# A change to a kernel

A Trainium2 kernel in raw Bass. Each change is traced through the code before it is run; then its result is given, and at the end why.

## The inputs

From the reference program:

~~~python
D_MODEL = 1024
BATCH = 1
SEQ = 256
DEPTH = 1
MLA_HEADS = 8
QK_NOPE_DIM = 64
QK_ROPE_DIM = 32
QK_HEAD_DIM = QK_NOPE_DIM + QK_ROPE_DIM
V_HEAD_DIM = 64
Q_LORA_RANK = 256
KV_LORA_RANK = 128
ROPE_THETA = 10000.0
Q_BLOCK = 128
MLA_OUT = MLA_HEADS * V_HEAD_DIM
MLA_IN = Q_LORA_RANK + KV_LORA_RANK + QK_ROPE_DIM
RWKV_HEADS = 8
RWKV_HEAD_DIM = 64
RWKV_DIM = RWKV_HEADS * RWKV_HEAD_DIM
DECAY_LORA = 64
ICLR_LORA = 64
VRES_LORA = 32
GATE_LORA = 128
RWKV_GN_EPS = 64e-5
RWKV_IN = 3 * RWKV_DIM + DECAY_LORA + ICLR_LORA + GATE_LORA
N_IN = MLA_IN + RWKV_IN
MIX_DIM = MLA_OUT + RWKV_DIM
N_EXPERTS = 32
TOP_K = 4
D_FF_EXPERT = D_MODEL
SWIGLU_LIMIT = 7.0
SWIGLU_ALPHA = 1.702
EXPERT_BLOCK = 128
DEEPNORM_ALPHA = (2 * DEPTH) ** 0.25
DEEPNORM_BETA = (8 * DEPTH) ** -0.25
LN_EPS = 1e-5
RMS_EPS = 1e-6
DEPTH_2 = 2
D_MIX = D_MODEL
HEAD_DIM = 64
FOX_WIDTH = D_MIX // 4
DIL_WIDTH = D_MIX // 4
HGRN_WIDTH = D_MIX // 2
FOX_HEADS = FOX_WIDTH // HEAD_DIM
HGRN_EXPAND = 128
def setup_inputs(seed=0):
    out = dict(first_inputs(seed))
    for name, value in second_inputs(seed + 1).items():
        if name != "x":
            out[name + "_2"] = value
    return out
def setup_inputs(seed=0):
    import zlib
    import numpy as np
    out = dict(_drawn_inputs(seed))
    spreads = {}
    factors = {'q_norm_g': 3.226,
     'kv_norm_g': 3.079,
     'mla_out_g': 2.913,
     'rwkv_w2': 4.918,
     'rwkv_a2': 3.145,
     'rwkv_k_k': 5.948,
     'rwkv_k_a': 5.257,
     'rwkv_gn_g': 4.098,
     'rwkv_gn_b': 4.517,
     'router_b': 3.451,
     'exp_b1': 7.83,
     'exp_b2': 5.177,
     'ffn1_norm_2': 4.718,
     'mix_norm_2': 4.033,
     'hgrn_lower_bounds_2': 32.443,
     'hgrn_out_norm_2': 24.764,
     'ffn2_norm_2': 5.658,
     'final_norm_2': 8.212}
    for name, (base, spread) in spreads.items():
        noise = np.random.default_rng([zlib.crc32(name.encode()), seed]).standard_normal(out[name].shape)
        drawn = base * np.exp(spread * noise) if base else spread * noise
        out[name] = jnp.asarray(drawn.astype(out[name].dtype))
    for name, factor in factors.items():
        out[name] = (out[name] * factor).astype(out[name].dtype)
    return out
~~~

## The kernel

This version passes the check below. Parts that the changes do not touch are left out, as marked.

~~~python
from contextlib import ExitStack
import numpy as np
import concourse.bass as bass
from concourse import mybir
ALU = mybir.AluOpType
ACT = mybir.ActivationFunctionType
F32 = mybir.dt.float32
F32R = mybir.dt.float32r
I32 = mybir.dt.int32
U8 = mybir.dt.uint8
AX_X = mybir.AxisListType.X
P = 128
T = 256
# ... lines 14 to 17 left out
HEADS = 8
# ... lines 19 to 21 left out
RW = 512
HP = RW // P
RWT = 14
CH = 64
NCH = T // CH
EXP_M05 = float(np.exp(-0.5))
# ... lines 28 to 36 left out
RING = 12
RING2 = 4
SLOT = 2048
ADA_UNITS, IN_UNITS = 24, 8
WO_SLOTS = (11, 8, 9)
EXPERT_UNITS = 12
FFN_UNITS, MIX_UNITS, WOUT_UNITS = 33, 14, 4
LAYER_UNITS = 2 * FFN_UNITS + MIX_UNITS + WOUT_UNITS
ADA_THIRD = ADA_UNITS // 3
ORDER = ([("ada0", n, n) for n in range(ADA_THIRD)] + [("in", n, (8 + n) % RING) for n in range(IN_UNITS)]
         + [("ada1", n, (n + 4) % 8) for n in range(ADA_THIRD)] + [("ada2", n, (n + 4) % 8) for n in range(ADA_THIRD)]
         + [("wo", n, slot) for n, slot in enumerate(WO_SLOTS)])
UNIT = {(kind, n): u for u, (kind, n, _) in enumerate(ORDER)}
SLOT_OF = [slot for _, _, slot in ORDER]
U_EXP = len(ORDER)
SCRATCH = 8
# ... lines 53 to 66 left out
def shape_constants():
    i = np.arange(P)
    f = np.float32
    base, rwkv = {}, {}
# ... lines 71 to 108 left out
    row, col = i[:, None] % CH, np.arange(CH)[None]
# ... lines 110 to 115 left out
    rwkv["no_start"] = np.tile((np.arange(HP * T) % CH != 0), (P, 1))
# ... lines 117 to 121 left out
    at, where = 0, {}
    for name, a in parts.items():
        where[name] = (at, a.shape[1])
# ... lines 125 to 136 left out
    at, out = base, {}
# ... lines 138 to 147 left out
        self.engine, self.sem, self.own, self.count = engine, sem, own, {}
    def tell(self, ins, name):
        self.count[name] = self.count.get(name, 0) + 1
        ins.then_inc(self.sem(name), 1)
    def step(self, ins, name=None):
        name = name or self.own
        self.tell(ins, name)
        self.engine.wait_ge(self.sem(name), self.count[name])
# ... lines 156 to 164 left out
    def sem(self, name):
        return self.pool[self.names.setdefault(name, len(self.names))]
# ... lines 167 to 173 left out
def build(nc, A, out, stop=None):
    with ExitStack() as ctx:
        names = {}
        def sb(name, shape, dt=F32, where=ctx, align=32):
            names[name] = names.get(name, 0) + 1
            if names[name] > 1:
                name = f"{name}_{names[name]}"
            return where.enter_context(nc.sbuf_tensor(name, shape, dt, align_bytes=align))
        xT = sb("xT", [P, DC, T])
        hT = sb("hT", [P, DC, T])
# ... lines 184 to 187 left out
        ring = sb("ring", [P, RING, SLOT], where=to_experts, align=1024)
        bank = [ctx.enter_context(nc.psum_tensor(f"bank{i}", [P, 512], F32)) for i in range(8)]
        loaded = [ctx.enter_context(nc.semaphore(f"slot_loaded{i}")) for i in range(RING)]
# ... lines 191 to 195 left out
        used = ctx.enter_context(nc.semaphore("ring_units_used"))
        used_down = ctx.enter_context(nc.semaphore("down_units_used"))
        loaded_odd = [ctx.enter_context(nc.semaphore(f"odd_slot_loaded{i}")) for i in range(8)]
# ... lines 199 to 201 left out
        ident, ones, heads64 = const("ident"), const("ones"), const("heads64")
        def par(name, c=0, n=1):
            return params[:, AT[name] + c:AT[name] + c + n]
        def slot3(k, c):
            return ring[:, k, :].rearrange("p (c n) -> p c n", c=c)
        def load_unit(sp, kind, n, src, c=None):
# ... lines 208 to 219 left out
        def sum_ada(pe, third, b, units=range(ADA_THIRD)):
            for n in units:
                unit_ready(pe, f"ada{third}", n)
                for j in range(4):
                    ins = nc.tensor.matmul(b[32 * j:32 * j + 32, :], c_wide[:, n, :], ring[:, unit_slot(f"ada{third}", n), 512 * j:512 * j + 512],
                                           start=(n == 0), stop=(n == ADA_THIRD - 1), skip_group_check=True)
                ins.then_inc(used, 1)
            return ins
        def turned_columns(tiles):
            return tiles.rearrange("p (k j x) -> p j k x", k=4, j=4)[:, :, :, 0]
# ... lines 230 to 238 left out
        ps = sb("ps", [P, RWT, T], where=block1)
        c_wide = sb("c_wide", [P, DC, 32], where=block1)
        mod_rows = sb("mod_rows", [P, 512], where=block1)
# ... lines 242 to 271 left out
        with ExitStack() as c1, Stage(nc, pool) as S:
            x_in = ps[:, 0:2 * D // T, :].rearrange("p (a c) t -> p a (c t)", a=TT)
            rows = sb("param_rows", [P, 2, P], where=c1)
# ... lines 275 to 290 left out
            roots = sb("latent_roots", [P, 2, T], where=c1)
# ... lines 292 to 306 left out
            def tile_low(dve, n):
                dve.wait_ge(sem("high_ready"), n + 1)
                nc.vector.tensor_tensor(w_parts[1][:, n % 3, :, :], tile_weights(n), w_parts[0][:, n % 3, :, :].bitcast(F32),
                                        ALU.subtract).then_inc(sem("low_ready"), 1)
            @S.block.sync
            def _(sp):
                sp.dma_start(rows[:, :, :], A["param_rows"].rearrange("(a p) d -> p a d", p=P)).then_inc(sem("rows_loaded"), 16)
# ... lines 314 to 318 left out
                for n in range(IN_UNITS):
                    at = 0 if n == 0 else 416 + 256 * (n - 1)
                    load_unit(sp, "in", n, cols8(A["w_in"][0], at), DC)
                    if n == 0:
                        sp.dma_start(base[:, FIRST:BASE_N], A["const_base"][:, FIRST:BASE_N]).then_inc(sem("tables_loaded"), 16)
                        sp.dma_start(posi[turn_rows, :], A["positions"].to_broadcast([P - NOPE, T])).then_inc(sem("tables_loaded"), 16)
# ... lines 325 to 332 left out
            def _(act):
# ... lines 334 to 341 left out
                act.wait_ge(used, UNIT[("ada0", ADA_THIRD - 1)] + 1)
# ... lines 343 to 349 left out
                for n in range(N_TILES):
# ... lines 351 to 353 left out
                    if n < N_MLA:
                        dst = (kv_lat[:, :], k_rot[turn_rows, :], q_lat[:, 0, :], q_lat[:, 1, :])[n]
                        src = bank[n][turn_rows, 0:T] if n == 1 else bank[n][:, 0:T]
# ... lines 357 to 380 left out
            def _(dve):
# ... lines 382 to 408 left out
                dve.wait_ge(sem("mod_turned"), 1)
                dst, bias = mod_third(0)
# ... lines 411 to 454 left out
            def _(pe):
                pe.wait_ge(sem("base_loaded"), 16)
                pe.wait_ge(sem("rows_loaded"), 16)
                nc.tensor.transpose(bank[1][:, 0:N_B], rows[0:N_B, 1, :], ident[0:N_B, 0:N_B]).then_inc(sem("params_turned"), 1)
                nc.tensor.transpose(bank[0][:, 0:N_A], rows[0:N_A, 0, :], ident[0:N_A, 0:N_A]).then_inc(sem("params_turned"), 1)
# ... lines 460 to 468 left out
                pe.wait_ge(sem("mod_rows_ready"), 1)
                for k in range(4):
                    ins = nc.tensor.transpose(bank[3][:, P * k:P * k + P], mod_rows[:, P * k:P * k + P], ident)
                ins.then_inc(sem("mod_turned"), 1)
                for n in range(N_TILES):
# ... lines 474 to 476 left out
                    if n == 6:
# ... lines 478 to 480 left out
                        nc.tensor.matmul(bank[6][:, T:2 * T], ones, squares[:, 2, :], start=True, stop=True).then_inc(sem("latent_sums"), 1)
                    for k, (w, h) in enumerate(parts_of([part[:, n % 3, :, :] for part in w_parts], h_parts)):
                        for c in range(DC):
# ... lines 484 to 486 left out
                            if k == 0 and c == 0 and n >= 4 and n % 2 == 0:
                                ins.then_inc(used, 1)
                    ins.then_inc(sem("tile_ready"), 1)
                pe.wait_ge(sem("tile_ready"), N_TILES)
                pe.sem_inc(used, 1)
        if stop == "inproj":
            return
# ... lines 494 to 500 stand in the diff
                    if h >= 2:
                        pe.wait_ge(sem("masked"), h - 1)
                    for a in range(TT):
                        ins = nc.tensor.matmul(bank[h % 2][:, AT_KEYS[a]:AT_KEYS[a] + KEYS[a]], lhs(h, a), rhs(h, KEYS[a]), start=True, stop=True)
                    ins.then_inc(sem("scores_ready"), 1)
                def turn(h):
                    pe.wait_ge(sem("probs_scaled"), h + 1)
                    if h >= 2:
                        pe.wait_ge(sem("turned_taken"), h - 1)
                    for j in range(3):
                        ins = nc.tensor.transpose(bank[2 + h % 2][:, P * j:P * j + P], S.probs[:, h % 2, P * j:P * j + P], ident)
                    ins.then_inc(sem("probs_turned"), 1)
                def values(h):
                    pe.wait_ge(sem("turned_taken"), h + 1)
                    if h >= 4 and h % 2 == 0:
                        pe.wait_ge(sem("out_taken"), h // 2 - 1)
                    o = bank[4 + h // 2 % 2][64 * (h % 2):64 * (h % 2) + 64, :]
                    nc.tensor.matmul(o[:, 0:T], v(h, 0), S.turned[:, h % 2, 0:T], start=True, stop=False, skip_group_check=True)
                    nc.tensor.matmul(o[:, P:T], v(h, 1), S.turned[:, h % 2, T:T + P], start=False, stop=True,
                                     skip_group_check=True).then_inc(sem("out_ready"), 1)
                scores(0)
                scores(1)
                before_turns()
                for h in range(n):
                    if h + 2 < n:
                        scores(h + 2)
# ... lines 527 to 532 stand in the diff
                def soften(h):
                    b = h % 2
# ... lines 535 to 552 left out
                    st.tell(nc.vector.tensor_copy(dst(pair), bank[4 + pair % 2][:, 0:T]), "out_taken")
# ... lines 554 to 564 left out
            def scalar(act, st, S, after_two):
                sem = S.sem
                def exps(h):
# ... lines 568 to 571 left out
                    for a in range(TT):
                        at = slice(AT_KEYS[a], AT_KEYS[a] + KEYS[a])
                        st.tell(nc.scalar.activation(S.probs[:, b, at], S.masked[:, b, at], ACT.Exp, bias=S.shift[:, b, a:a + 1],
                                                     scale=scale, accum_out=S.den[:, b, a:a + 1]), "probs_ready")
# ... lines 576 to 586 left out
        def attention_buffers(S, where):
# ... lines 588 to 590 left out
            S.peak = sb("peak", [P, 2, TT], where=where)
            S.shift = sb("shift", [P, 2, TT], where=where)
# ... lines 593 to 601 stand in the diff
            PAIRS = HEADS // 2
            def heads_of(i):
                return slice(2 * i, 2 * i + 2)
# ... lines 605 to 612 left out
            def _(pe):
                def pair(i):
                    if i >= 2:
                        pe.wait_ge(sem("q_taken"), i - 1)
# ... lines 617 to 631 left out
                def before_turns():
                    other_pairs()
                    pe.wait_ge(sem("v_taken"), TT)
                    pe.wait_ge(sem("k_taken"), PAIRS)
# ... lines 636 to 657 stand in the diff
                def take(i):
                    act.wait_ge(sem("q_ready"), i + 1)
                    st.tell(nc.scalar.activation(q_all[:, heads_of(i), :], pairs_of(bank[6 + i % 2][:, :]), ACT.Copy), "q_taken")
                    act.wait_ge(sem("k_ready"), i + 1)
                    st.tell(nc.scalar.activation(k_all[0:NOPE, heads_of(i), :], pairs_of(bank[4 + i % 2][0:NOPE, :]), ACT.Copy), "k_taken")
# ... lines 663 to 682 stand in the diff
                def rotate(i):
                    dve.wait_ge(sem("q_taken"), i + 1)
                    own, partner, turned = (b[r, heads_of(i), :] for b, r in ((q_all, own_rows), (q_all, partner_rows), (tmp, own_rows)))
                    nc.vector.tensor_tensor(turned, partner, tab[partner_rows, 3:4, :].to_broadcast([ROPE, 2, T]), ALU.mult)
                    st.step(nc.vector.tensor_tensor(own, own, tab[own_rows, 2:3, :].to_broadcast([ROPE, 2, T]), ALU.mult))
                    st.tell(nc.vector.tensor_tensor(own, own, turned, ALU.add), "rotated")
                def after_softening(h):
                    if h < PAIRS:
                        rotate(h)
                    if h == 1:
# ... lines 693 to 707 stand in the diff
        rwkv = block1.enter_context(ExitStack())
        rc = sb("rwkv_const", [P, RWKV_N], where=rwkv)
        alpha_rho = sb("alpha_rho", [P, HP, 2, T], where=rwkv)
        beta = sb("beta", [P, HP, T], where=rwkv)
        gate = sb("gate", [P, HP, T], where=rwkv)
# ... lines 713 to 718 stand in the diff
        kappa = ps[:, 4:8, :]
        ring_scratch = [ring[:, SCRATCH + j // 2, 1024 * (j % 2):1024 * (j % 2) + 1024] for j in range(8)]
        def rconst(name):
            at, n = RWKV_AT[name]
            return rc[:, at:at + n]
        def flat(ap):
# ... lines 725 to 733 stand in the diff
                sp.dma_start(wo_first[:, :, :], wo_rows(0)).then_inc(wo_first_loaded, 16)
                for n in range(ADA_THIRD):
                    load_ada(sp, 2, n)
            @S.block.tensor
            def _(pe):
                pe.wait_ge(recurrence_in, 48)
                for m in range(HP):
                    nc.tensor.matmul(bank[m // 2][:, T * (m % 2):T * (m % 2) + T], lora[0:64, P * m:P * m + P], ps[0:64, 12, :],
                                     start=True, stop=True).then_inc(sem("decay_ready"), 1)
# ... lines 743 to 778 stand in the diff
                for m in range(HP):
                    act.wait_ge(sem("decay_ready"), m // 2 * 2 + 2)
                    ins = nc.scalar.activation(sig[:, T * m:T * m + T], bank[m // 2][:, T * (m % 2):T * (m % 2) + T], ACT.Sigmoid,
                                               bias=par("rwkv_w0", m))
                st.tell(ins, "acts_done")
                for m in range(HP):
                    act.wait_ge(sem("iclr_ready"), m // 2 * 2 + 2)
# ... lines 786 to 801 stand in the diff
                    st.tell(nc.scalar.activation(nat[:, which, n % 2, :], bank[n % 4][:, :], ACT.Copy), "nat_taken")
# ... lines 803 to 836 stand in the diff
        NS = HP * 2 * TT
        with ExitStack() as c5, Stage(nc, pool) as S:
            sem = S.sem
            lt_a3, a2_a4 = (ring[:, SCRATCH + j, :].rearrange("p (s x t) -> p s x t", s=NS, x=2) for j in range(2))
# ... lines 841 to 845 left out
            us = w_kv_flat[:, 0:2 * RW].rearrange("p (a x y i) -> p a x y i", a=TT, x=HP, y=2)
            ta_t = sb("ta_t", [P, HP, T], where=c5)
            step_m = sb("step_m", [P, NCH, HP, P], where=c5)
            state = sb("state", [P, 2, HP, 64], where=c5)
# ... lines 850 to 855 stand in the diff
                return slice(P * hp + 64 * h2, P * hp + 64 * h2 + 64)
            def tokens(a, ph):
                return slice(P * a + CH * ph, P * a + CH * ph + CH)
# ... lines 859 to 864 left out
            def _(sp):
                sp.wait_ge(sem("ta_ready"), 1)
                load_unit(sp, "wo", 0, wo_rows(1), 2)
                for n in range(0, 8, 2):
                    k = (n + 4) % 8
                    sp.wait_ge(used, UNIT[("ada2", n + 1)] + 1)
                    sp.dma_start(ring[:, k:k + 2, :], up_rows(0, k)).then_inc(loaded[k], 16)
# ... lines 872 to 882 left out
            def _(pe):
# ... lines 884 to 981 left out
                for hp in range(HP):
                    for a in range(TT):
# ... lines 984 to 989 left out
                        for h2 in range(2):
                            for ph in range(2):
                                r = half_rows(ph)
# ... lines 993 to 998 stand in the diff
                    pe.wait_ge(sem("state_ready"), c)
                    for hp in range(HP):
# ... lines 1001 to 1005 left out
                pe.wait_ge(sem("states_ready"), 2 * (NCH - 1))
# ... lines 1007 to 1014 left out
                for ph in range(2):
                    for hp in range(HP):
                        for a in range(TT):
                            c = 2 * a + ph
                            at = CH * (2 * hp + a)
# ... lines 1020 to 1025 stand in the diff
                pe.wait_ge(sem("u_taken"), 2)
                for hp in range(HP):
                    for a in range(TT):
                        at = CH * (2 * hp + a)
# ... lines 1030 to 1041 left out
            def _(act):
                st = Steps(act, sem, "act_step")
                for h2 in range(2):
                    rows, other = half_rows(h2), half_rows(1 - h2)
# ... lines 1046 to 1048 left out
                nc.scalar.activation(states[:, 0, :, :], ident[:, None, :].to_broadcast([P, HP, P]), ACT.Copy, scale=0.0).then_inc(sem("cleared"), 1)
                for n in range(len(LEVELS)):
                    for q in range(2):
# ... lines 1052 to 1055 left out
                            act.wait_ge(sem("inv_ready"), q + 1)
                        st.tell(nc.scalar.activation(xs[:, 8 * q:8 * q + 8, :], bank[q][:, :].rearrange("p (s t) -> p s t", t=CH), ACT.Copy), "x_taken")
# ... lines 1058 to 1063 stand in the diff
                act.wait_ge(sem("cleared"), 1)
                act.wait_ge(sem("m_ready"), 1)
                for ph in range(2):
                    for h2 in range(2):
                        rows = half_rows(h2)
                        for a in range(TT):
# ... lines 1070 to 1075 stand in the diff
                        rows = half_rows(h2)
                        st.tell(nc.scalar.activation(states[rows, c, :, rows], state[rows, c % 2, :, :], ACT.Copy), "states_ready")
                act.wait_ge(used, UNIT[("ada2", ADA_THIRD - 1)] + 1)
# ... lines 1079 to 1082 left out
            def _(dve):
# ... lines 1084 to 1101 left out
                    st.step(nc.vector.tensor_tensor(inv_t[:, part, :], inv_t[:, part, :], eight("same"), ALU.add), "inv_ready")
# ... lines 1103 to 1105 left out
                    st.step(nc.vector.tensor_tensor(inv[:, part, :], inv[:, part, :], eight("same"), ALU.add), "inv_grown")
                mask(a2_a4, 3, 0, 6)
                for n, b in enumerate(LEVELS):
# ... lines 1109 to 1121 left out
                    if n == KAPPA_LEVEL + 2:
                        for m in range(HP):
                            nc.vector.tensor_scalar(gate[:, m, :], gate[:, m, :], par("rwkv_gn_g", m), None, ALU.mult)
# ... lines 1125 to 1130 stand in the diff
                        dve.wait_ge(sem("m_state"), c)
# ... lines 1132 to 1137 stand in the diff
                        ins = nc.vector.tensor_tensor(us[:, a, :, h2, :], bank[4 + a][:, :].rearrange("p (h x i) -> p h x i", h=HP, x=2)[:, :, h2, :],
                                                      za[:, 8 * h2 + a:8 * h2 + a + 7:2, 64:P], ALU.add)
                    st.tell(ins, "u_taken")
                dve.wait_ge(sem("mod_turned"), 1)
                dst, bias = mod_third(2)
# ... lines 1143 to 1148 left out
        with ExitStack() as c6, Stage(nc, pool) as S:
            sem = S.sem
            o = hT[:, 4:8, :]
            sq = sb("sq", [P, HP, T], where=c6)
# ... lines 1153 to 1159 left out
            def _(pe):
# ... lines 1161 to 1166 left out
                for j in range(2):
                    nc.tensor.matmul(bank[4 + j][:, :], heads64, pairs[j], start=True, stop=True).then_inc(sem("means"), 1)
# ... lines 1169 to 1172 left out
                for j in range(2):
                    pe.wait_ge(sem("squares"), j + 1)
                    nc.tensor.matmul(bank[6 + j][:, :], heads64, square_pairs[j], start=True, stop=True).then_inc(sem("vars"), 1)
# ... lines 1176 to 1179 left out
                for j in range(2):
                    pe.wait_ge(sem("roots"), j + 1)
                    ins = mix(6 + j)
                ins.then_inc(used, 1)
            @S.block.scalar
            def _(act):
                for j in range(2):
                    act.wait_ge(sem("centered"), j + 1)
                    nc.scalar.activation(square_pairs[j], pairs[j], ACT.Square).then_inc(sem("squares"), 1)
                for j in range(2):
                    act.wait_ge(sem("vars"), j + 1)
                    nc.scalar.activation(square_pairs[j], bank[6 + j][:, :], ACT.Sqrt, bias=64e-5, scale=1.0 / 64).then_inc(sem("roots"), 1)
            @S.block.vector
            def _(dve):
# ... lines 1194 to 1200 left out
                for j in range(2):
                    dve.wait_ge(sem("roots"), j + 1)
# ... lines 1203 to 1209 left out
        def layer_norm(S, x, root, sq, banks, total=None):
            sem = S.sem
            mean, var = bank[banks[0]][:, 0:T], bank[banks[1]][:, 0:T]
            def tensor(pe):
                if total is not None:
                    pe.wait_ge(sem("x_added"), 1)
                    nc.tensor.matmul(mean, ones, total, start=True, stop=True).then_inc(sem("mean_ready"), 1)
                else:
                    for c in range(DC):
                        pe.wait_ge(sem("x_ready"), c + 1)
                        ins = nc.tensor.matmul(mean, ones, x[:, c, :], start=(c == 0), stop=(c == DC - 1))
                    ins.then_inc(sem("mean_ready"), 1)
                for c in range(DC):
                    if c % 2 == 0:
                        pe.wait_ge(sem("squares"), c // 2 + 1)
                    ins = nc.tensor.matmul(var, ones, sq[:, c, :], start=(c == 0), stop=(c == DC - 1))
                ins.then_inc(sem("var_ready"), 1)
            def scalar(act):
                for j in range(4):
                    act.wait_ge(sem("centered"), j + 1)
                    nc.scalar.activation(sq[:, 2 * j:2 * j + 2, :], x[:, 2 * j:2 * j + 2, :], ACT.Square).then_inc(sem("squares"), 1)
                act.wait_ge(sem("var_ready"), 1)
                nc.scalar.activation(root, var, ACT.Sqrt, bias=1e-5, scale=1.0 / D).then_inc(sem("root_ready"), 1)
# ... lines 1233 to 1250 left out
        with ExitStack() as c7, Stage(nc, pool) as S:
            sem = S.sem
            sq = h_nat[:, :, :].rearrange("p a (c t) -> p (a c) t", t=T)
            root = sb("root", [P, T], where=c7)
# ... lines 1255 to 1274 left out
            def _(sp):
# ... lines 1276 to 1278 left out
                for n in (2, 3, 0, 1):
                    if 8 + n in WO_SLOTS:
                        sp.wait_ge(used, UNIT[("wo", WO_SLOTS.index(8 + n))] + 1)
# ... lines 1282 to 1284 left out
            def _(pe):
# ... lines 1286 to 1294 left out
                pe.sem_inc(used, 2)
# ... lines 1296 to 1419 left out
        PAIRS = E // 2
        LAST = PAIRS - 1
        with ExitStack() as c8:
# ... lines 1423 to 1432 left out
            with nc.Fori(0, n_passes) as p, Stage(nc, pool) as S:
                sem = S.sem
                @S.block.sync
                def _(sp):
                    def load_up(e, side):
                        for k in range(0, 8, 2):
                            sp.wait_ge(used, p * (8 * E) + (e * 8 + (U_EXP - 16 + k + 2)))
                            dst, done = ((ring, loaded), (ring_odd, loaded_odd))[side]
                            sp.dma_start(dst[:, k:k + 2, :], up_rows(e % E if isinstance(e, int) else e, k)).then_inc(done[k], 16)
                    def load_down(e):
                        for k in range(4):
                            sp.wait_ge(used_down, p * (4 * E) + (e * 4 + (k + 1 - 4)))
                            src = A["exp_w2"][0, 0 if isinstance(e, int) and e == E else e, T * k:T * k + T, :]
# ... lines 1446 to 1454 left out
                    for k in range(8):
                        sp.wait_ge(used, p * (8 * E) + (8 * E + (U_EXP - 16 + k + 1)))
                        src = A["exp_w2"][0, E - 2 + k // 4, T * (k % 4):T * (k % 4) + T, :]
# ... lines 1458 to 1717 left out
        def load2(sp, u):
# ... lines 1719 to 1721 left out
            dst = ring2[:, u % RING2, :]
            if n < FFN_UNITS or n >= U_FFN2:
                which = "ffn1" if n < FFN_UNITS else "ffn2"
                mat, g = ffn_unit(n if n < FFN_UNITS else n - U_FFN2)
                w = A[f"{which}_w_{mat}_2"]
                if mat == "down":
                    dst = dst.rearrange("p (x n) -> p x n", x=2)
                    src = w[L, T * g:T * g + T, :].rearrange("(x p) n -> p x n", p=P)
                else:
                    dst = dst.rearrange("p (c n) -> p c n", c=DC)
                    src = w[L, :, T * g:T * g + T].rearrange("(c p) n -> p c n", p=P)
            else:
                dst = dst.rearrange("p (c n) -> p c n", c=DC)
# ... lines 1735 to 1748 left out
        root = sb("root", [P, T])
# ... lines 1750 to 1825 left out
                nc.scalar.activation(root[:, :], total, ACT.Sqrt, bias=1e-6, scale=1.0 / D).then_inc(sem(f + "root"), 1)
            def turn_root(dve):
                dve.wait_ge(sem(f + "root"), 1)
# ... lines 1829 to 1847 left out
            def tensor(pe):
                pe.wait_ge(sem("halves_added"), 2)
                for c in range(2):
                    ins = nc.tensor.matmul(mean, ones, halves[:, c, :], start=(c == 0), stop=(c == 1))
                ins.then_inc(sem("mean_ready"), 1)
                for c in range(4):
                    pe.wait_ge(sem("pairs_added"), c // 2 + 1)
                    ins = nc.tensor.matmul(var, ones, squares[:, 4 * (c // 2) + c % 2, :], start=(c == 0), stop=(c == 3))
                ins.then_inc(sem("var_ready"), 1)
# ... lines 1857 to 1907 left out
        def ffn(S, f, L, base_unit, norm_name, first, flip, update, after, tables=None, opens=None):
# ... lines 1909 to 2143 left out
                def turn(h):
                    pe.wait_ge(sem(f + "probs_scaled"), h + 1)
                    if h:
                        pe.wait_ge(sem(f + "turned_taken"), h)
                    for j in range(3):
                        ins = nc.tensor.transpose(bk[4][:, P * j:P * j + P], probs[:, h % 2, P * j:P * j + P], ident)
                    ins.then_inc(sem(f + "probs_turned"), 1)
# ... lines 2151 to 2168 left out
                        pe.wait_ge(sem(f + "factors"), n)
# ... lines 2170 to 2179 left out
                    pe.wait_ge(sem(f + "factors"), NLEV)
# ... lines 2181 to 2422 left out
                        st.step(nc.vector.tensor_tensor(q_, q_, prev, ALU.mult), f + "factors")
# ... lines 2424 to 2435 left out
                        st.step(nc.vector.tensor_tensor(k4[:, :, 0, :], k4[:, :, 0, :], halves[:, :, 1:2].to_broadcast([P, blocks, b]), ALU.mult), f + "factors")
# ... lines 2437 to 2544 left out
                        ins = nc.vector.tensor_scalar(part_[:, :, :], const("ones")[:, 0:DC].unsqueeze(2).to_broadcast([P, DC, FOX_ROWS]), 0.0, None, ALU.mult)
# ... lines 2546 to 2629 left out
    rows = np.zeros((2 * P, P), np.float32)
# ... lines 2631 to 2636 left out
def kernel(**inputs):
# ... lines 2638 to 2646 left out
    A = {n: nc.dram_tensor(f"in_{n}_dram", a.shape, mybir.dt.from_np(a.dtype), kind="ExternalInput").ap()
# ... lines 2648 to 2652 left out
~~~

## The check

Each version is built for the chip and then run in the instruction-level simulator with its race detector on. The run must end, and the outputs must be finite and agree with the reference within bounds. A version can fail by a data race, a semaphore race, a deadlock, NaN or inf, wrong values, a read of memory that it has not written, or a refusal by the build. The simulator fills memory that was never written with NaN and refuses most reads of bytes that still belong to an earlier tile. The race detector takes semaphore waits and drains, with what follows from them, as order. Queue order serves between TensorE's matmuls and transposes, except in the row-tile case below; on another engine it does not order a compute instruction's write after an earlier compute instruction's read, whatever the distance. It also counts as data races, when nothing orders them, two engines on one PSUM bank and 32-partition quadrant, reads included; two matmuls from different row tiles of one tiling mode into one bank and quadrant; and two Pool instructions in which different Q7 cores both read or both write the same 16 partitions, the cores being counted from each operand's start partition. A wait on an engine's compute instruction covers its earlier compute instructions. Most reads of SBUF or PSUM bytes last written under another tensor's name are refused, padding included.

## Change 1, to the kernel above

~~~diff
--- before.py
+++ after.py
@@ -494,7 +494,7 @@
         KEYS = (P, T)
         AT_KEYS = (0, P)
         def attention(n, scale):
-            def tensor(pe, S, lhs, rhs, v, queries_ready, before_turns):
+            def tensor(pe, S, lhs, rhs, v, queries_ready, before_turns, aside):
                 sem = S.sem
                 def scores(h):
                     queries_ready(h)
@@ -527,6 +527,7 @@
                     if h:
                         values(h - 1)
                     turn(h)
+                    aside(h)
                 values(n - 1)
             def vector(dve, st, S, mask, dst, after_softening):
                 sem = S.sem
@@ -593,9 +594,8 @@
             S.den = sb("den", [P, 2, TT], where=where)
         with ExitStack() as c3, Stage(nc, pool) as S:
             sem = S.sem
-            sq = sb("sq", [P, 4, T], where=c3)
-            root = sb("root", [P, T], where=c3)
-            kk_raw, kk_root = ring[:, SCRATCH + 3, 0:1024], ring[:, SCRATCH + 3, 1024:2048]
+            kk_squares = ring[:, SCRATCH + 3, 1024:2048]
+            key_norm, spread = ring[:, SCRATCH + 3, 0:T], ring[:, SCRATCH + 3, T:T + P]
             v_nat = sb("v_nat", [P, TT, HEADS * VDIM], where=c3)
             attention_buffers(S, c3)
             att_pe, att_dve, att_act = attention(HEADS, float(QK ** -0.5))
@@ -636,22 +636,22 @@
                 def queries_ready(h):
                     pe.wait_ge(sem("rotated"), h // 2 + 1)
                     pe.wait_ge(sem("k_taken"), h // 2 + 1)
+                def aside(h):
+                    if h == 0:
+                        pe.wait_ge(sem("q_taken"), PAIRS)
+                        pe.wait_ge(sem("kk_squares"), 1)
+                        for m in range(HP):
+                            ins = nc.tensor.matmul(bank[7][32 * m:32 * m + 32, 0:T], heads64[:, 48:80], kk_squares[:, T * m:T * m + T],
+                                                   start=True, stop=True)
+                        ins.then_inc(sem("kk_sums"), 1)
+                    sum_ada(pe, 1, bank[6], range(h, h + 1))
                 pair(0)
                 pair(1)
                 att_pe(pe, S,
                        lambda h, a: q_all[0:QK, h, P * a:P * a + P],
                        lambda h, keys: k_all[:, h, 0:keys],
                        lambda h, a: v_nat[:, a, VDIM * h:VDIM * h + VDIM],
-                       queries_ready, before_turns)
-                pe.wait_ge(sem("out_squares"), 1)
-                pe.wait_ge(sem("q_taken"), PAIRS)
-                for c in range(4):
-                    ins = nc.tensor.matmul(bank[6][:, 0:T], ones, sq[:, c, :], start=(c == 0), stop=(c == 3))
-                ins.then_inc(sem("sums"), 1)
-                pe.wait_ge(sem("kk_squares"), 1)
-                pe.wait_ge(sem("out_taken"), PAIRS)
-                for j in range(2):
-                    nc.tensor.matmul(bank[5 + 2 * j][:, :], heads64, kk_root[:, 512 * j:512 * j + 512], start=True, stop=True).then_inc(sem("kk_sums"), 1)
+                       queries_ready, before_turns, aside)
             @S.block.scalar
             def _(act):
                 st = Steps(act, sem, "act_step")
@@ -663,20 +663,18 @@
                 def take_others():
                     for i in range(2, PAIRS):
                         take(i)
+                    for m in range(HP):
+                        ins = nc.scalar.activation(kk_squares[:, T * m:T * m + T], ps[:, 4 + m, :], ACT.Square, scale=par("rwkv_k_k", m))
+                    st.tell(ins, "kk_squares")
                 nc.scalar.activation(ps[0:64, 12, :], ps[0:64, 12, :], ACT.Tanh)
                 nc.scalar.activation(ps[:, 13, :], ps[:, 13, :], ACT.Sigmoid)
                 for i in range(2):
                     take(i)
                 att_act(act, st, S, take_others)
-                act.wait_ge(sem("out_taken"), PAIRS)
-                st.tell(nc.scalar.activation(sq[:, :, :], hT[:, 0:4, :], ACT.Square), "out_squares")
-                act.wait_ge(sem("kk_made"), 1)
-                st.tell(nc.scalar.activation(kk_root, kk_raw, ACT.Square), "kk_squares")
-                act.wait_ge(sem("sums"), 1)
-                st.tell(nc.scalar.activation(root[:, :], bank[6][:, 0:T], ACT.Sqrt, bias=1e-6, scale=1.0 / 512), "roots")
-                act.wait_ge(sem("kk_sums"), 2)
-                for j in range(2):
-                    nc.scalar.activation(kk_root[:, 512 * j:512 * j + 512], bank[5 + 2 * j][:, :], ACT.Sqrt)
+                act.wait_ge(sem("kk_sums"), 1)
+                nc.scalar.activation(key_norm, bank[7][:, 0:T], ACT.Sqrt)
+                act.wait_ge(used, UNIT[("ada1", ADA_THIRD - 1)] + 1)
+                nc.scalar.activation(mod_rows[:, :], bank[6][:, :], ACT.Copy)
             @S.block.vector
             def _(dve):
                 st = Steps(dve, sem, "dve_step")
@@ -693,15 +691,12 @@
                         for a in range(TT):
                             dve.wait_ge(sem("v_ready"), a + 1)
                             st.tell(nc.vector.tensor_copy(v_nat[:, a, :], bank[2 + a][:, :]), "v_taken")
+                for m in range(HP):
+                    rows = slice(32 * m, 32 * m + 32)
+                    nc.vector.tensor_copy(spread[rows, :].rearrange("p (x j) -> p x j", x=2),
+                                          ident[rows, 32 * m:32 * m + 32:16].unsqueeze(2).to_broadcast([32, 2, 64]))
                 rotate(0)
                 att_dve(dve, st, S, const("causal3"), lambda pair: hT[:, pair, :], after_softening)
-                for m in range(HP):
-                    ins = nc.vector.tensor_scalar(kk_raw[:, T * m:T * m + T], ps[:, 4 + m, :], par("rwkv_k_k", m), None, ALU.mult)
-                st.tell(ins, "kk_made")
-                dve.wait_ge(sem("roots"), 1)
-                st.step(nc.vector.reciprocal(root[:, :], root[:, :]))
-                for c in range(4):
-                    nc.vector.scalar_tensor_tensor(hT[:, c, :], hT[:, c, :], par("mla_out_g", c), root[:, :], ALU.mult, ALU.mult)
         if stop == "mla":
             return
         mla.close()
@@ -713,6 +708,7 @@
         bonus = sb("bonus", [P, HP, T], where=rwkv)
         nat = sb("nat", [P, 4, TT, RW], where=rwkv)
         chunk_decay = sb("chunk_decay", [P, HP, NCH], where=rwkv)
+        one_less_ka = sb("one_less_ka", [P, HP], where=rwkv)
         wo_first = sb("wo_first", [P, 2, D], where=rwkv)
         def wo_rows(n):
             return A["w_o"][0][T * n:T * n + T, :].rearrange("(c p) n -> p c n", p=P)
@@ -725,9 +721,13 @@
             return ap.rearrange("p a t -> p (a t)")
         with ExitStack() as c4, Stage(nc, pool) as S:
             sem = S.sem
-            sig, csum, iclr, e2, e0, e1, kk, sq = ring_scratch
+            sig, csum, iclr, e2 = ring_scratch[0:4]
+            key_norm, spread, kk = ring_scratch[6][:, 0:T], ring_scratch[6][:, T:T + P], ring_scratch[7]
+            decays = ring[:, SCRATCH + 2, 0:NCH * HP * (CH + 1)].rearrange("p (h c t) -> p h c t", h=HP, c=NCH)
+            factor, rk = flat(beta[:, :, :]), hT[:, 4:8, :]
             r, k, v = ps[:, 0:4, :], ps[:, 4:8, :], ps[:, 8:12, :]
             three = lambda ap: ap.rearrange("p (a t) -> p a t", t=T)
+            in_chunks = lambda ap: ap.rearrange("p h (c t) -> p h c t", c=NCH)
             @S.block.sync
             def _(sp):
                 sp.dma_start(rc[:, :], A["const_rwkv"]).then_inc(sem("const_loaded"), 16)
@@ -743,36 +743,37 @@
                 for m in range(HP):
                     nc.tensor.matmul(bank[2 + m // 2][:, T * (m % 2):T * (m % 2) + T], lora[64:128, P * m:P * m + P], ps[64:128, 12, :],
                                      start=True, stop=True).then_inc(sem("iclr_ready"), 1)
+                pe.wait_ge(sem("norm_inverted"), 1)
+                for m in range(HP):
+                    ins = nc.tensor.matmul(bank[6 + m // 2][:, T * (m % 2):T * (m % 2) + T], spread[32 * m:32 * m + 32, :],
+                                           key_norm[32 * m:32 * m + 32, :], start=True, stop=True)
+                ins.then_inc(sem("norm_spread"), 1)
                 for m in range(HP):
                     ins = nc.tensor.matmul(bank[4 + m // 2][:, T * (m % 2):T * (m % 2) + T], g2[:, P * m:P * m + P], ps[:, 13, :],
                                            start=True, stop=True)
                 ins.then_inc(sem("gate_ready"), 1)
-                sum_ada(pe, 1, bank[6])
+                def turn(n, src):
+                    for m in range(HP):
+                        ins = nc.tensor.transpose(bank[n % 4][:, P * m:P * m + P], src(m)[:, P * (n % 2):P * (n % 2) + P], ident)
+                    ins.then_inc(sem("nat_ready"), 1)
+                pe.wait_ge(sem("acts_done"), 2)
+                for n in range(2):
+                    turn(n, lambda m: v[:, m, :])
+                pe.wait_ge(sem("gate_taken"), 1)
+                for k in range(4):
+                    ins = nc.tensor.transpose(bank[4][:, P * k:P * k + P], mod_rows[:, P * k:P * k + P], ident)
+                ins.then_inc(sem("mod_turned"), 1)
                 pe.wait_ge(sem("rk_ready"), 1)
-                pe.wait_ge(sem("gate_taken"), 1)
                 for j in range(2):
-                    ins = nc.tensor.matmul(bank[4 + j][:, :], heads64, sq[:, 512 * j:512 * j + 512], start=True, stop=True)
+                    ins = nc.tensor.matmul(bank[6 + j][:, :], heads64, flat(rk[:, 2 * j:2 * j + 2, :]), start=True, stop=True)
                 ins.then_inc(sem("bonus_ready"), 1)
-                order = [(3, lambda m: v[:, m, :], None), (0, lambda m: alpha_rho[:, m, 0, :], 1), (1, lambda m: beta[:, m, :], 2),
-                         (2, lambda m: kappa[:, m, :], 3)]
-                n = 0
-                for which, src, need in order:
-                    if need:
-                        pe.wait_ge(sem("factors"), need)
+                for which, src in enumerate((lambda m: alpha_rho[:, m, 0, :], lambda m: beta[:, m, :], lambda m: kappa[:, m, :])):
+                    pe.wait_ge(sem("factors"), which + 1)
                     for a in range(TT):
-                        if n == 0:
-                            pe.wait_ge(sem("acts_done"), 2)
+                        n = 2 + 2 * which + a
                         if n >= 4:
                             pe.wait_ge(sem("nat_taken"), n - 3)
-                        for m in range(HP):
-                            ins = nc.tensor.transpose(bank[n % 4][:, P * m:P * m + P], src(m)[:, P * a:P * a + P], ident)
-                        ins.then_inc(sem("nat_ready"), 1)
-                        n += 1
-                    if which == 3:
-                        pe.wait_ge(sem("mod_rows_ready"), 1)
-                        for k in range(4):
-                            ins = nc.tensor.transpose(bank[7][:, P * k:P * k + P], mod_rows[:, P * k:P * k + P], ident)
-                        ins.then_inc(sem("mod_turned"), 1)
+                        turn(n, src)
             @S.block.scalar
             def _(act):
                 st = Steps(act, sem, "act_step")
@@ -786,16 +787,18 @@
                     ins = nc.scalar.activation(iclr[:, T * m:T * m + T], bank[2 + m // 2][:, T * (m % 2):T * (m % 2) + T], ACT.Sigmoid,
                                                bias=par("rwkv_a0", m))
                 st.tell(ins, "acts_done")
+                act.wait_ge(sem("bias_made"), 1)
+                for m in range(HP):
+                    ins = nc.scalar.activation(factor[:, T * m:T * m + T], iclr[:, T * m:T * m + T], ACT.Identity, bias=one_less_ka[:, m:m + 1],
+                                               scale=par("rwkv_k_a", m))
+                st.tell(ins, "factor_ready")
                 act.wait_ge(sem("gate_ready"), 1)
                 for j in range(2):
                     ins = nc.scalar.activation(flat(gate[:, 2 * j:2 * j + 2, :]), bank[4 + j][:, :], ACT.Copy)
                 st.tell(ins, "gate_taken")
-                act.wait_ge(used, UNIT[("ada1", ADA_THIRD - 1)] + 1)
-                st.tell(nc.scalar.activation(mod_rows[:, :], bank[6][:, :], ACT.Copy), "mod_rows_ready")
-                act.wait_ge(sem("csum_ready"), 2)
-                st.tell(nc.scalar.activation(e1, csum, ACT.Exp, scale=-EXP_M05), "exps")
+                act.wait_ge(sem("csum_ready"), 1)
+                st.tell(nc.scalar.activation(decays[:, :, :, 1:CH + 1], in_chunks(three(csum)), ACT.Exp, scale=-EXP_M05), "exps")
                 st.tell(nc.scalar.activation(e2, csum, ACT.Exp, scale=EXP_M05), "exps")
-                st.tell(nc.scalar.activation(e0, e0, ACT.Exp, scale=-EXP_M05), "exps")
                 for n in range(8):
                     which = (3, 0, 1, 2)[n // 2]
                     act.wait_ge(sem("nat_ready"), n + 1)
@@ -803,34 +806,39 @@
             @S.block.vector
             def _(dve):
                 st = Steps(dve, sem, "dve_step")
-                st.step(nc.vector.tensor_scalar(sq, sq, 1e-12, None, ALU.max))
-                st.step(nc.vector.reciprocal(sq, sq))
-                st.step(nc.vector.tensor_tensor(kk, kk, sq, ALU.mult))
+                st.step(nc.vector.tensor_scalar(key_norm, key_norm, 1e-12, None, ALU.max))
+                st.tell(nc.vector.reciprocal(key_norm, key_norm), "norm_inverted")
+                st.tell(nc.vector.tensor_scalar(one_less_ka[:, :], par("rwkv_k_a", 0, HP), -1.0, 1.0, ALU.mult, ALU.add), "bias_made")
+                nc.vector.memset(decays[:, :, :, 0:1], 1.0)
+                dve.wait_ge(sem("norm_spread"), 1)
+                for m in range(HP):
+                    ins = nc.vector.scalar_tensor_tensor(kk[:, T * m:T * m + T], k[:, m, :], par("rwkv_k_k", m),
+                                                         bank[6 + m // 2][:, T * (m % 2):T * (m % 2) + T], ALU.mult, ALU.mult)
+                st.tell(ins, "kk_ready")
                 dve.wait_ge(sem("const_loaded"), 16)
                 dve.wait_ge(sem("acts_done"), 1)
-                st.step(nc.vector.tensor_tensor_scan(csum, rconst("no_start"), sig, 0.0, ALU.mult, ALU.add), "csum_ready")
-                st.step(nc.vector.tensor_tensor(e0, csum, sig, ALU.subtract), "csum_ready")
-                dve.wait_ge(sem("acts_done"), 2)
+                st.tell(nc.vector.tensor_tensor_scan(csum, rconst("no_start"), sig, 0.0, ALU.mult, ALU.add), "csum_ready")
+                dve.wait_ge(sem("kk_ready"), 1)
+                dve.wait_ge(sem("factor_ready"), 1)
+                st.step(nc.vector.tensor_tensor(flat(k), flat(k), factor, ALU.mult))
                 for m in range(HP):
-                    ins = nc.vector.tensor_scalar(beta[:, m, :], iclr[:, T * m:T * m + T], 1.0, par("rwkv_k_a", m), ALU.subtract, ALU.mult)
-                st.step(ins)
-                st.step(nc.vector.scalar_tensor_tensor(flat(k), flat(beta[:, :, :]), 1.0, flat(k), ALU.add, ALU.mult))
-                for m in range(HP):
-                    ins = nc.vector.scalar_tensor_tensor(sq[:, T * m:T * m + T], r[:, m, :], par("rwkv_r_k", m), k[:, m, :], ALU.mult, ALU.mult)
+                    ins = nc.vector.scalar_tensor_tensor(rk[:, m, :], r[:, m, :], par("rwkv_r_k", m), k[:, m, :], ALU.mult, ALU.mult)
                 st.tell(ins, "rk_ready")
-                dve.wait_ge(sem("exps"), 3)
-                st.tell(nc.vector.scalar_tensor_tensor(alpha_rho[:, :, 0, :], three(kk), -1.0, three(e0), ALU.mult, ALU.mult), "factors")
+                dve.wait_ge(sem("exps"), 1)
+                st.tell(nc.vector.scalar_tensor_tensor(in_chunks(alpha_rho[:, :, 0, :]), in_chunks(three(kk)), -1.0, decays[:, :, :, 0:CH],
+                                                       ALU.mult, ALU.mult), "factors")
                 st.step(nc.vector.tensor_tensor(kk, kk, iclr, ALU.mult))
+                dve.wait_ge(sem("exps"), 2)
                 st.tell(nc.vector.tensor_tensor(flat(beta[:, :, :]), kk, e2, ALU.mult), "factors")
                 st.tell(nc.vector.tensor_tensor(flat(k), flat(k), e2, ALU.mult), "factors")
-                nc.vector.tensor_tensor(alpha_rho[:, :, 1, :], r, three(e1), ALU.mult)
-                nc.vector.tensor_copy(chunk_decay[:, :, :], three(e1)[:, :, CH - 1:T:CH])
+                nc.vector.tensor_tensor(in_chunks(alpha_rho[:, :, 1, :]), in_chunks(r), decays[:, :, :, 1:CH + 1], ALU.mult)
+                nc.vector.tensor_copy(chunk_decay[:, :, :], decays[:, :, :, CH])
                 dve.wait_ge(sem("bonus_ready"), 1)
                 for j in range(2):
-                    nc.vector.tensor_tensor(flat(bonus[:, 2 * j:2 * j + 2, :]), bank[4 + j][:, :], flat(v[:, 2 * j:2 * j + 2, :]), ALU.mult)
+                    nc.vector.tensor_tensor(bonus[:, 2 * j:2 * j + 2, :].rearrange("p a t -> p (a t)"), bank[6 + j][:, :], flat(v[:, 2 * j:2 * j + 2, :]), ALU.mult)
                 dve.wait_ge(sem("mod_turned"), 1)
                 dst, bias = mod_third(1)
-                st.step(nc.vector.tensor_tensor(dst, turned_columns(bank[7][:, :]), bias, ALU.add))
+                st.step(nc.vector.tensor_tensor(dst, turned_columns(bank[4][:, :]), bias, ALU.add))
                 nc.vector.tensor_scalar(mod[:, 16:24], mod[:, 16:24], 1.0, None, ALU.add)
         if stop == "rwkv_prep":
             return
@@ -850,6 +858,7 @@
             states = sb("states", [P, NCH, HP, P], where=c5)
             LEVELS = (2, 4, 8, 16, 32)
             KAPPA_LEVEL = 1
+            out_squares, out_root = ps[:, 0:4, :], ps[:, 12, :]
             def system(h2, hp, a):
                 return 8 * h2 + 2 * hp + a
             def head_cols(h2, hp):
@@ -993,6 +1002,8 @@
                                 ins = nc.tensor.matmul(bank[ph][half_rows(h2), at:at + 64], nat[r, 2, a, head_cols(h2, hp)],
                                                        nat[r, 3, a, head_cols(h2, hp)], start=False, stop=False, skip_group_check=True)
                 ins.then_inc(sem("n_ready"), 1)
+                pe.wait_ge(sem("out_squares_added"), 2)
+                nc.tensor.matmul(bank[3][:, 0:T], ones, out_squares[:, 0, :], start=True, stop=True).then_inc(sem("out_sum"), 1)
                 sum_ada(pe, 2, bank[2], range(0, 4))
                 pe.wait_ge(sem("m_taken"), 4)
                 for c in range(1, NCH - 1):
@@ -1020,6 +1031,7 @@
                             nc.tensor.matmul(bank[6 + ph][:, at:at + CH], states[:, c, hp, :], alpha_rho[:, hp, 1, CH * c:CH * c + CH],
                                              start=(hp == 0 and a == 0), stop=False, skip_group_check=True)
                 pe.wait_ge(sem("mod_rows_ready"), 1)
+                pe.wait_ge(sem("out_root"), 1)
                 for k in range(4):
                     ins = nc.tensor.transpose(bank[3][:, P * k:P * k + P], mod_rows[:, P * k:P * k + P], ident)
                 ins.then_inc(sem("mod_turned"), 1)
@@ -1058,6 +1070,7 @@
                 for q in range(2):
                     act.wait_ge(sem("a2v_ready"), q + 1)
                     st.tell(nc.scalar.activation(flat(a2v[:, 8 * q:8 * q + 8, :]), bank[6 + q][:, :], ACT.Copy), "a2v_taken")
+                st.tell(nc.scalar.activation(out_squares, hT[:, 0:4, :], ACT.Square), "out_squares")
                 act.wait_ge(sem("ta_ready"), 1)
                 for ph in range(2):
                     st.tell(nc.scalar.activation(chunks(ta_t[:, :, :], ph), bank[4 + ph][:, :].rearrange("p (s t) -> p s t", t=CH), ACT.Copy), "ta_taken")
@@ -1070,6 +1083,8 @@
                             ins = nc.scalar.activation(step_m[rows, 2 * a + ph, :, rows],
                                                        bank[6 + ph][rows, T * a:T * a + T].rearrange("p (h j) -> p h j", h=HP), ACT.Copy)
                         st.tell(ins, "m_taken")
+                act.wait_ge(sem("out_sum"), 1)
+                st.tell(nc.scalar.activation(out_root, bank[3][:, 0:T], ACT.Sqrt, bias=1e-6, scale=1.0 / 512), "out_root")
                 for c in range(1, NCH):
                     act.wait_ge(sem("state_ready"), c)
                     for h2 in range(2):
@@ -1125,6 +1140,9 @@
                 for k in range(4):
                     dve.wait_ge(sem("za_ready"), k + 1)
                     st.tell(nc.vector.tensor_copy(flat(za[:, 4 * k:4 * k + 4, :]), bank[k][:, :]), "za_taken")
+                dve.wait_ge(sem("out_squares"), 1)
+                for n in (2, 1):
+                    st.step(nc.vector.tensor_tensor(out_squares[:, 0:n, :], out_squares[:, 0:n, :], out_squares[:, n:2 * n, :], ALU.add), "out_squares_added")
                 dve.wait_ge(sem("n_ready"), 1)
                 for c in range(NCH - 1):
                     if c:
@@ -1132,6 +1150,10 @@
                         dve.wait_ge(sem("states_ready"), 2 * (c - 1))
                     st.tell(nc.vector.tensor_tensor(state[:, (c + 1) % 2, :, :], bank[c % 2][:, T * (c // 2):T * (c // 2) + T].rearrange("p (h i) -> p h i", h=HP),
                                                     chunk_decay[:, :, c:c + 1].to_broadcast([P, HP, 64]), ALU.mult), "state_ready")
+                dve.wait_ge(sem("out_root"), 1)
+                st.step(nc.vector.reciprocal(out_root, out_root))
+                for c in range(4):
+                    nc.vector.scalar_tensor_tensor(hT[:, c, :], hT[:, c, :], par("mla_out_g", c), out_root, ALU.mult, ALU.mult)
                 for a in range(TT):
                     dve.wait_ge(sem("u_ready"), a + 1)
                     for h2 in range(2):
~~~

### Trace

1. Diff in order.
 - `attention`: new callback `aside(h)`, run after `turn(h)`.
 - c3 buffers: `sq`, `root`, `kk_raw` and `kk_root` go. `kk_squares` (slot 11, 1024:2048), `key_norm` (slot 11, 0:256) and `spread` (slot 11, 256:384) come.
 - c3 PE: four 32-column matmuls into `bank[7]`; `sum_ada` third 1 into `bank[6]`, one unit per head. The old tail blocks go.
 - c3 ACT: squares in `take_others`; Sqrt of `bank[7]` into `key_norm`; `bank[6]` into `mod_rows`.
 - c3 DVE: builds `spread`; the MLA norm goes.
 - c4 names: `decays` (slot 10), `factor` over `beta`, `rk` over `hT[:, 4:8]`, `one_less_ka`.
 - c4 PE: `norm_spread` matmuls into banks 6 and 7; `turn`; `mod_turned` in bank 4; the bonus in 6 and 7.
 - c4 ACT and DVE: `bias_made`, `factor_ready`, `kk_ready`, two `exps` in place of three.
 - c5: the MLA norm moves here, with `out_squares`, `out_root`, `out_sum` in `bank[3]`.

2. `aside(0)`: could `bank[6]` or `bank[7]` still be read by ACT as q pairs? `take(i)` reads `bank[6 + i % 2]`, and PE waits `q_taken >= PAIRS` = 4, after the last such read. ACT posts `kk_squares` after `take(3)` in `take_others`. Pairs 2 and 3 are issued in `before_turns`, ahead of `turn(0)`, so PE has already supplied what ACT needs and no cycle is visible. The four outputs are `bank[7][32*m:32*m+32]` with K=128. They are column tiles on four quadrants and all use the full rows, so no two row tiles meet.

3. `sum_ada(pe, 1, bank[6], range(h, h + 1))` for h = 0..7: start at n=0, stop at n=7, one `used` increment per unit, eight in all, the same total as before. ACT waits `UNIT[("ada1", 7)] + 1` before reading `bank[6]`, and `kk_sums` before `bank[7]`. Those reads are ordered. Where the ada1 loads are issued is left out.

4. Values of `kk_squares` to `key_norm`. `heads64[:, 48:80]` holds columns 48..63 of head 0 and 64..79 of head 1, if `heads64` is the block mask its name and earlier use suggest. Rows 32m..32m+15 then hold head 0's sum and 32m+16..32m+31 head 1's. `spread` takes ident columns 32m and 32m+16, each repeated 64 times, so row 32m has ones at 0:64 and row 32m+16 at 64:128. The product spreads each head's norm over its 64 partitions, as intended.

5. First reads across stages. In c4, `ring_scratch[6]` is slot 11 at 0:1024, so `key_norm` and `spread` are the c3 bytes under the same tensor, `ring`. `kk` is slot 11's upper half, written fresh. `decays` needs 4·4·65 = 1040 elements of slot 10's 2048 and does not touch slot 11. Removed `e0`, `e1` and the old `sq` lived in slots 10 and 11; no printed line reads them afterwards.

6. The c4 `norm_spread` matmuls:
 `bank[6 + m // 2][:, T * (m % 2):...], spread[32 * m:32 * m + 32, :], key_norm[32 * m:32 * m + 32, :]`.
 Running m:
 - m=0: operands on partitions 0..31, row tile 0, output `bank[6]` columns 0:256, all four quadrants.
 - m=1: partitions 32..63, row tile 32, output `bank[6]` columns 256:512, all four quadrants.
 - m=2: row tile 64, `bank[7]` 0:256.
 - m=3: row tile 96, `bank[7]` 256:512.
 Does anything separate m=0 from m=1? One wait, `norm_inverted`, stands before the loop, and one increment, `norm_spread`, after it. Inside the loop there is neither a wait nor an increment.

7. Is queue order enough here? The Trainium skill's TensorE page says the tile row comes from where the operands start in SBUF, and that matmuls on distinct row groups run concurrently, starts about 4 ns apart. The PSUM page states that two TensorE writes from different row tiles into one bank and quadrant raise a collision, and that software must order them. Disjoint columns do not help: a bank within a quadrant is one unit. All four matmuls have K=32 and M=128, hence one tiling mode. The check names precisely this pair a data race and excepts row tiles from queue order. So m=0 against m=1 in `bank[6]` is unordered, and m=2 against m=3 in `bank[7]` repeats it.

8. Do neighbouring row-tiled matmuls keep clear? The decay group uses `lora[0:64]` into banks 0 and 1; the iclr group uses `lora[64:128]` into banks 2 and 3. Each bank sees one row tile. In c5's printed `bank[ph]` matmuls, `r = half_rows(ph)` goes with `bank[ph]`, again one row tile per bank. Of these, the new loop alone mixes two in one bank and quadrant.

9. Rest of c4. `kk` is read from banks 6 and 7 by DVE; the bonus matmuls there wait `rk_ready`, which follows those reads and `wait_ge(kk_ready, 1)`. `bank[4]` is re-used after `gate_taken`. The memset of `decays[..., 0:1]` precedes the awaited `kk_ready` on DVE, so the later read of column 0 is covered; ACT writes columns 1..64 only. `factor` is written by ACT, consumed by a `step`, then overwritten as `beta`: ordered. `turn(n)` with n=0,1 is v, then 2..7; ACT's `(3, 0, 1, 2)[n // 2]` matches, and `nat_taken >= n - 3` guards `bank[n % 4]`.

10. c5. `out_squares_added` reaches 2 after DVE's `za_taken` copies, so `bank[3]` has been read by then. ACT reads the sum after `out_sum`, and the later `mod_rows` transposes into `bank[3]` wait `out_root`, which closes that re-use. DVE sums n=2, then n=1, by `step`, leaving the total in slot 0. `out_root` on `ps[:, 12, :]` comes a stage after its last LoRA read.

11. Forecast: nothing printed points to a hang, a missing write or a refusal before c4. The row-tile clash comes at the start of c4, before any wrong value could be compared, and is present on every schedule because nothing in the loop orders the pair. The expected first failure is a data race on `bank[6]` between the m=0 and m=1 `norm_spread` matmuls.

Verdict before the run: it fails with a data race (chance of passing: 5 in 100).

### Result

The version failed with a data race.

~~~text
PsumBankConflict: PSUM bank conflict (core 0): PE WRITE(bank6) and the earlier PE WRITE(bank6) both use PSUM bank 6, partitions 0-31, and nothing orders them: the earlier instruction is PE instruction #616 and engine PE is only synchronized with PE instructions through #607. PSUM collision: two Tensor Engine matmuls from different row tiles (stationary operands at SBUF partitions 0 and 32, tiling mode 32x128) write the same PSUM bank quadrant (partitions 0-127 and 0-127) without ordering. The PE array runs different row tiles of one tiling mode concurrently; on trn2 this is NRT error 1004 (PSUM_COLLISION) at 4 or more fp32 columns per matmul and silently wrong sums at 1-2 columns.
Prior Instruction I-1487 :  PE Matmult wait:S[stage3]>=1 out=[dt.float32@bank6_set:[[512, 128], [1, 256]]] in=[dt.float32@ring_set+22528:[[24576, 32], [1, 256]], dt.float32@ring_set+22784:[[24576, 32], [1, 128]]] start_tensor_calc=True stop_tensor_calc=True tile_size=(32, 128) tile_position=(0, 0) 
Current Instruction I-1488 :  PE Matmult out=[dt.float32@bank6_set+256:[[512, 128], [1, 256]]] in=[dt.float32@ring_set+808960:[[24576, 32], [1, 256]], dt.float32@ring_set+809216:[[24576, 32], [1, 128]]] start_tensor_calc=True stop_tensor_calc=True tile_size=(32, 128) tile_position=(32, 0) 
~~~

## Trying a fix

Steps 6 and 7 found it: the message's instructions I-1487 and I-1488 are m=0 and m=1 of the `norm_spread` loop, row tiles 0 and 32 in `bank6`. A completed m=0, m=2 pair must precede m=1, m=3; a wait supplies this and keeps the layout.

~~~diff
--- before.py
+++ after.py
@@ -745,8 +745,11 @@
                                      start=True, stop=True).then_inc(sem("iclr_ready"), 1)
                 pe.wait_ge(sem("norm_inverted"), 1)
-                for m in range(HP):
-                    ins = nc.tensor.matmul(bank[6 + m // 2][:, T * (m % 2):T * (m % 2) + T], spread[32 * m:32 * m + 32, :],
-                                           key_norm[32 * m:32 * m + 32, :], start=True, stop=True)
-                ins.then_inc(sem("norm_spread"), 1)
+                for side in range(2):
+                    if side:
+                        pe.wait_ge(sem("norm_spread"), 1)
+                    for m in range(side, HP, 2):
+                        ins = nc.tensor.matmul(bank[6 + m // 2][:, T * (m % 2):T * (m % 2) + T], spread[32 * m:32 * m + 32, :],
+                                               key_norm[32 * m:32 * m + 32, :], start=True, stop=True)
+                    ins.then_inc(sem("norm_spread"), 1)
                 for m in range(HP):
                     ins = nc.tensor.matmul(bank[4 + m // 2][:, T * (m % 2):T * (m % 2) + T], g2[:, P * m:P * m + P], ps[:, 13, :],
@@ -811,5 +814,5 @@
                 st.tell(nc.vector.tensor_scalar(one_less_ka[:, :], par("rwkv_k_a", 0, HP), -1.0, 1.0, ALU.mult, ALU.add), "bias_made")
                 nc.vector.memset(decays[:, :, :, 0:1], 1.0)
-                dve.wait_ge(sem("norm_spread"), 1)
+                dve.wait_ge(sem("norm_spread"), 2)
                 for m in range(HP):
                     ins = nc.vector.scalar_tensor_tensor(kk[:, T * m:T * m + T], k[:, m, :], par("rwkv_k_k", m),
~~~

The wait on m=2's increment also covers m=0, so each bank's second row tile follows its first. Vector waits for count 2, which covers all four products; the second increment follows the PE wait. No semaphore name or buffer is added. The remaining risk is a fault in the later stages that this conflict hid, such as the moved normalisation of `hT` meeting a left-out reader. Chance of passing: 76 in 100.

The patched version failed with a data race.

~~~text
RaceCondition: Single-core race (core 0)
READ(ring) without proper synchronization with prior op WRITE(ring) which is Activation instruction #99, but this READ is only synchronized with Activation instructions through #94.
Prior Instruction I-1555 : ACT Activation wait:S[stage2]>=2 out=[dt.float32@ring_set+18432:[[24576, 128], [1, 256]]] in=[dt.float32@bank2_set:[[512, 128], [1, 256]], dt.float32@params_set+89:[[256, 128], [1, 1]], 1, 0] func=ActivationFunctionType.Sigmoid 
Current Instruction I-1563 : ACT Activation wait:S[stage14]>=1 out=[dt.float32@beta_set:[[1024, 128], [1, 256]]] in=[dt.float32@ring_set+18432:[[24576, 128], [1, 256]], dt.float32@one_less_ka_set:[[4, 128], [1, 1]], dt.float32@params_set+97:[[256, 128], [1, 1]], 0] func=ActivationFunctionType.Identity 
~~~

### A second try, on top of the first

The run shows the `bank6` conflict gone; a fault it hid now shows. Both instructions are on ACT. I-1555, Activation #99, writes sigmoid m=0 into `iclr`: offset 18432 is 9 * 2048, the start of slot 9. I-1563 reads those bytes into `factor`, held in `beta`. It waits only `bias_made`, a Vector increment, and ACT is known done only through #94. The change moved this product from Vector, which waited `acts_done >= 2`, to ACT; its added activation set the fault off. The repair must supply ACT's wait on its own second `acts_done`, which covers all four sigmoids. A similar missing own-engine wait stands on Vector: `alpha_rho` reads `kk` in the change's chunked shape and the next instruction overwrites `kk`, so that `tell` becomes a `step`.

~~~diff
--- before.py
+++ after.py
@@ -792,4 +792,5 @@
                 st.tell(ins, "acts_done")
                 act.wait_ge(sem("bias_made"), 1)
+                act.wait_ge(sem("acts_done"), 2)
                 for m in range(HP):
                     ins = nc.scalar.activation(factor[:, T * m:T * m + T], iclr[:, T * m:T * m + T], ACT.Identity, bias=one_less_ka[:, m:m + 1],
@@ -829,5 +830,5 @@
                 st.tell(ins, "rk_ready")
                 dve.wait_ge(sem("exps"), 1)
-                st.tell(nc.vector.scalar_tensor_tensor(in_chunks(alpha_rho[:, :, 0, :]), in_chunks(three(kk)), -1.0, decays[:, :, :, 0:CH],
+                st.step(nc.vector.scalar_tensor_tensor(in_chunks(alpha_rho[:, :, 0, :]), in_chunks(three(kk)), -1.0, decays[:, :, :, 0:CH],
                                                        ALU.mult, ALU.mult), "factors")
                 st.step(nc.vector.tensor_tensor(kk, kk, iclr, ALU.mult))
~~~

ACT posts both `acts_done` increments before the new wait, so it cannot deadlock, and it covers every `iclr` write read by the four `factor` activations. The `step` waits for the first `factors` increment, with later ones issued after it; PE's counts stay the same. No name or buffer is added. Faults beyond this point, above all in the c5 normalisation and its left-out neighbours, remain possible and hold the chance down. Chance of passing: 77 in 100.

The patched version passed the check.

The run bears out ACT's `acts_done` wait and, at PE, the two-wave `norm_spread` loop; the patched version was not run on a chip. Both faults are cured. Each odd-m product gives up its overlap with the even pair, the other bank's included. The `step` on `alpha_rho` was never tested alone: the kernel before the change has a `tell` before the same overwrite of `kk` and passes, so its need is unproven.

## Why change 1 failed

For the bank conflict, the rule is the check's and the Trainium skill's PSUM page: different row tiles of one tiling mode may not write one bank and quadrant at once, disjoint columns notwithstanding. At 256 fp32 columns that page gives error 1004, so the fault is real on the chip too. m=2 and m=3 have the same shape in `bank[7]`. Before the change, the key-norm products used `heads64` and `kk_root` over all 128 rows, one row tile, so queue order served.

For the second fault, the rule is that ACT's queue order does not make an earlier write visible to a later read on ACT: a wait that covers the write, or a drain, must stand between. Before the change, Vector's `acts_done` wait served as that order for `iclr`. `bias_made` cannot replace it, since Vector raises it after making `one_less_ka` and without waiting for the sigmoids. The Trainium skill's VectorE page reports stale same-engine reads for other cases, including a ScalarE accumulator output used as the next scale, and there one intervening DVE op removed them. Here three activations stand between each sigmoid and its reader, so the run shows the check's race and not that a chip would read stale bytes.

The trace in hindsight. Steps 6 and 7 decided the first failure: they ran m=0 and m=1, found different row tiles in `bank[6]`, and found no wait between them.

Step 9 passed over the second race. It followed `factor` from ACT to Vector, but not `iclr`, which ACT both writes and reads for `factor`. The second run reported it, and the patched version passes with the added wait.

Step 4 guessed at `heads64`, whose contents are left out, and step 3 left the ada1 loads open. The patched version changes neither the `heads64` selection nor the `sum_ada` calls, and its pass supports both.

To carry over. When a matmul is cut to row tiles, of 32 or of 64 partitions, tabulate each one's operand start partition and output bank: two row tiles of one tiling mode in one bank and quadrant need a wait or a drain between them, even at disjoint columns. When a computation moves to the engine that made its input, move the wait for that input too, unless another wait or a drain already covers it.
